# A change to a kernel

A Trainium2 kernel in raw Bass. Each change is traced through the code before it is run; then its result is given, and at the end why.

## The inputs

From the reference program:

~~~python
D_MODEL = 1024
BATCH = 1
SEQ = 512
DEPTH = 1
N_META = 16
EPS = 1e-6
ATT_HEADS = 8
ATT_HEAD_DIM = 64
ATT_WIDTH = ATT_HEADS * ATT_HEAD_DIM
Q_BLOCK = 128
HGRN_HEADS = 8
HGRN_K = 128
HGRN_V = 128
HGRN_KEY_WIDTH = HGRN_HEADS * HGRN_K
HGRN_WIDTH = HGRN_HEADS * HGRN_V
HGRN_CHUNK = 64
N_GROUPS = 4
EXPERTS_PER_GROUP = 8
N_EXPERTS = N_GROUPS * EXPERTS_PER_GROUP
TOP_K = 2
EXPERT_FF = 512
MOE_BLOCK = 128
IN_SIZES = (ATT_WIDTH, ATT_WIDTH, ATT_WIDTH, ATT_HEADS, HGRN_KEY_WIDTH, HGRN_KEY_WIDTH, HGRN_WIDTH, HGRN_WIDTH, D_MODEL, D_MODEL)
IN_WIDTH = sum(IN_SIZES)
D_FF = 2816
FOURIER_GROUPS = 8
FOURIER_GROUP_DIM = 64
D_FOURIER = FOURIER_GROUPS * FOURIER_GROUP_DIM
D_SCONV = 512
SCONV_WIDTH = 3
DN_HEADS = 4
DN_HEAD_DIM = 128
D_DN = DN_HEADS * DN_HEAD_DIM
DN_CONV_WIDTH = 3
CHUNK = 64
N_BRANCH = 3
PROJ_SIZES = (D_FOURIER, 3 * D_SCONV, 3 * D_DN, D_DN, 2 * DN_HEADS, 2 * DN_HEADS, N_BRANCH * D_MODEL)
_drawn_inputs = setup_inputs
def setup_inputs(seed=0):
    out = dict(first_inputs(seed))
    for name, value in second_inputs(seed + 1).items():
        if name != "x":
            out[name + "_2"] = value
    return out
def setup_inputs(seed=0):
    import zlib
    import numpy as np
    out = dict(_drawn_inputs(seed))
    spreads = {}
    factors = {'hgrn_norm_w': 3.416, 'b_router_group': 6.093, 'b_router_expert': 4.662, 'dn_norm_2': 3.91}
    for name, (base, spread) in spreads.items():
        noise = np.random.default_rng([zlib.crc32(name.encode()), seed]).standard_normal(out[name].shape)
        drawn = base * np.exp(spread * noise) if base else spread * noise
        out[name] = jnp.asarray(drawn.astype(out[name].dtype))
    for name, factor in factors.items():
        out[name] = (out[name] * factor).astype(out[name].dtype)
    return out
~~~

## The kernel

This version passes the check below. Parts that the changes do not touch are left out, as marked.

~~~python
from contextlib import ExitStack
import numpy as np
import concourse.bass as bass
from concourse import mybir
F32 = mybir.dt.float32
F32R = mybir.dt.float32r
I32 = mybir.dt.int32
U32 = mybir.dt.uint32
ALU = mybir.AluOpType
ACT = mybir.ActivationFunctionType
AX = mybir.AxisListType.X
MUL, ADD, SUB, MAX = ALU.mult, ALU.add, ALU.subtract, ALU.max
D, NM, S, L = 1024, 16, 512, 528
# ... lines 14 to 33 left out
    at, n = {}, 0
    for name, w in widths.items():
        at[name] = n
# ... lines 37 to 85 left out
    def next(self):
        self.n += 1
        return self.sem
# ... lines 89 to 91 left out
    def at(self, n):
        return self.sem, self.base + n
    def last(self):
        return self.sem, self.base + self.n
class Signals:
    def __init__(self, nc):
        self.nc, self.idle, self.open, self.count = nc, {}, [], 0
    def take(self, engine, name):
        idle = self.idle.setdefault(engine, [])
        if idle:
            sem, base = idle.pop(0)
        else:
            self.count += 1
            sem, base = self.nc.alloc_semaphore(f"{engine}_{name}{self.count}"), 0
        s = Sig(sem, base, engine)
        self.open.append(s)
        return s
    def pe(self, name):
        return self.take("pe", name)
    def dve(self, name):
        return self.take("dve", name)
    def act(self, name):
        return self.take("act", name)
# ... lines 115 to 125 left out
class K:
    def __init__(self, nc, a, out):
        self.nc, self.a, self.out = nc, a, out
        self.P, self.V, self.A, self.G, self.SP = nc.tensor, nc.vector, nc.scalar, nc.gpsimd, nc.sync
        self.sig = Signals(nc)
        self.ps = nc.alloc_psum_tensor("ps", [128, 8, 512], F32).ap()
# ... lines 132 to 142 left out
        self.ident = self.con["id"]
        self.wf, self.wr = sb("wf", [128, 8, 8]), sb("wr", [128, 8, 36])
        self.hT = sb("hT", [128, 8, L])
        self.uT, self.ul = self.both("uT", [128, 8, L])
# ... lines 147 to 153 left out
        at = -(-self.nc.sbuf_base // 32) * 32
        x = st.enter_context(self.nc.sbuf_tensor(name, shape, F32)).ap() if st else self.sb(name, shape)
        return x, self.nc.alloc_sbuf_tensor_at(name + "r", shape, F32R, offset=at).ap()
    def at(self, name, shape, offset, dt=F32):
        return self.nc.alloc_sbuf_tensor_at(name, shape, dt, offset=offset).ap()
    def high(self, st, name):
        self.uh = st.enter_context(self.nc.sbuf_tensor(name, [128, 8, L], F32R)).ap()
    def mm(self, out, lhsT, rhs, start, stop):
        return self.P.matmul(out, lhsT, rhs, start=start, stop=stop, skip_group_check=True)
# ... lines 163 to 171 left out
    def take(self, *banks):
        for value in dict.fromkeys(v for b in banks for v in self.until[b]):
            self.P.wait_ge(*value)
        for b in banks:
            self.until[b] = ()
# ... lines 177 to 193 left out
    def take_back(self, n):
        first = len(self.slots) - n
        self.order = [s for s in self.order if s < first]
        self.idle_landed += [(self.landed[s], self.landings[s]) for s in range(first, first + n)]
    def load(self, src, n, *readers_done):
        s = self.order.pop(0)
        self.order.append(s)
        for value in self.reuse[s]:
            self.SP.wait_ge(*value)
        self.SP.dma_start(self.slots[s][0][:, 0:n], src).then_inc(self.landed[s], 16)
# ... lines 204 to 213 left out
    def join(self, *sigs):
        for eng in (self.P, self.V, self.A, self.G):
            for s in sigs:
                eng.wait_ge(*s.last())
# ... lines 218 to 226 left out
def linear(k, b, w, x, r0, r1, first=None):
    for t in range(len(w)):
        if first:
            k.P.wait_ge(*first.at(t + 1))
# ... lines 231 to 233 left out
def linear3(k, b, w, xh, xl, r0, r1, first=None, at=0):
    wh, wl = w
    n = len(wh)
    for t in range(n):
        if first:
            k.P.wait_ge(*first.at(at + t + 1))
# ... lines 240 to 244 left out
def beside3(k, parts, banks, ws, xh, xl, r0, r1, t):
    ins = []
    k.P.wait_ge(*parts.high.at(t + 1))
# ... lines 248 to 259 left out
class Norm:
# ... lines 261 to 263 left out
        sig = k.sig
        self.square, self.sumsq, self.log, self.root = sig.act("square"), sig.pe("sumsq"), sig.act("log"), sig.act("root")
        self.scaled = sig.dve("scaled")
# ... lines 267 to 294 left out
    def gathered_pe(self):
        k = self.k
        k.take(6, 7)
        k.P.wait_ge(*self.gathered.at(7))
        for j, (c0, c1) in enumerate(split(0, self.n)):
            ins = k.mm(k.ps[:, 6 + j, 0:c1 - c0], k.ones, k.rb[:, c0:c1], True, True)
        ins.then_inc(self.sumsq.next(), 1)
        k.give((6, 7), self.log.at(1))
# ... lines 303 to 312 left out
        k.A.activation(rb, rb, ACT.Exp, scale=-0.5).then_inc(self.root.next(), 1)
    def scale_dve(self, x, w, out, m, *values):
        k = self.k
        after(k.V, *values)
        if m == 0:
            k.V.wait_ge(*self.root.at(1))
        k.V.scalar_tensor_tensor(out=out[:, m, self.r0:L], in0=x[:, m, self.r0:L], scalar=w[m],
                                 in1=k.rb[:, 0:self.n], op0=MUL, op1=MUL).then_inc(self.scaled.next(), 1)
# ... lines 321 to 326 left out
class Entry:
    def __init__(self, k, r0, gains, y, hi, lo, ahead):
        self.k, self.r0, self.n, self.gains, self.W = k, r0, L - r0, gains, ahead
        self.y, self.hi, self.lo = y, hi, lo
        sig = k.sig
# ... lines 332 to 335 left out
    def high_act(self, m, added):
        k, c = self.k, slice(self.r0, L)
        k.A.wait_ge(*added.at(m + 1))
        k.A.activation(self.hi[:, m, c], k.hT[:, m, c], ACT.Copy, scale=self.gains[m]).then_inc(self.parts.high.next(), 1)
    def low_dve(self, m):
        k, c = self.k, slice(self.r0, L)
        k.V.wait_ge(*self.parts.high.at(m + 1))
        k.V.scalar_tensor_tensor(out=self.lo[:, m, c], in0=k.hT[:, m, c], scalar=self.gains[m],
                                 in1=self.hi[:, m, c].bitcast(F32), op0=MUL, op1=SUB).then_inc(self.parts.low.next(), 1)
# ... lines 345 to 372 left out
        k.A.activation(rb, rb, ACT.Exp, scale=-0.5).then_inc(self.root.next(), 1)
class Split:
    def __init__(self, k, name):
        self.k, self.place, self.size, self.before = k, [], [], {}
# ... lines 377 to 389 left out
    def cast_act(self, i):
        if i < len(self.place):
            self.k.A.wait_ge(*self.k.there(self.place[i]))
            self.k.A.copy(self.halves(i)[0], self.part(i)).then_inc(self.cast.next(), 1)
    def rest_dve(self, i):
        if i < len(self.place):
            self.k.V.wait_ge(*self.cast.at(i + 1))
            high, low = self.halves(i)
            self.k.V.tensor_tensor(low, self.part(i), high.bitcast(F32), SUB).then_inc(self.rest.next(), 1)
# ... lines 399 to 403 left out
        self.before[i] = j
# ... lines 405 to 411 left out
class Parts:
    def __init__(self, k, name):
        self.k, self.high, self.low = k, k.sig.act("high" + name), k.sig.dve("low" + name)
    def high_act(self, src, h, *values, scale=1.0):
        after(self.k.A, *values)
        (self.k.A.copy(h, src) if scale == 1.0 else self.k.A.mul(h, src, scale)).then_inc(self.high.next(), 1)
    def low_dve(self, src, h, l, i, *values, scale=1.0):
        V, h = self.k.V, h.bitcast(F32)
        after(V, *values)
        V.wait_ge(*self.high.at(i + 1))
        (V.tensor_tensor(l, src, h, SUB) if scale == 1.0 else V.scalar_tensor_tensor(
            out=l, in0=src, scalar=scale, in1=h, op0=MUL, op1=SUB)).then_inc(self.low.next(), 1)
def setup(k):
# ... lines 425 to 430 left out
    for m in range(4):
        k.SP.dma_start(k.hT[:, 2 * m:2 * m + 2, :], a["hT"][:, 2 * m:2 * m + 2, :]).then_inc(k.ld_h[m].landing(), 16)
# ... lines 433 to 442 left out
    def act(self, W):
        k = self.k
        for m in range(8):
            self.n.square_act(k.hT, m, k.ld_h[m // 2].last())
        W.cast_act(0)
        W.cast_act(1)
        self.n.root_act()
        for m in range(8):
            self.n.high_act(self.parts, m)
    def pe(self):
        for m in range(8):
            self.n.sum_pe(m)
    def dve(self, read, W):
        k = self.k
        W.rest_dve(0)
        W.rest_dve(1)
        for m in range(10):
            if m < 8:
                self.n.scale_dve(k.hT, [k.vec["mix"][:, i:i + 1] for i in range(8)], k.uT, m, k.ld_h[m // 2].last())
            if m >= 2:
                self.n.low_dve(self.parts, m - 2, read.at(m - 1))
class Attention:
# ... lines 465 to 472 left out
        self.prob, self.probT = sb("P", [128, 3, L]), sb("PT", [128, 3, 5, 128])
        self.sm = sb("sm", [128, 3, 4])
        sig = k.sig
# ... lines 476 to 484 left out
        self.W = Split(k, "a")
        k.lend(*k.both("amore", [128, 3, SLOT], st))
        self.bank = {}
# ... lines 488 to 493 left out
    def pe(self):
        k, P = self.k, self.k.P
        P.wait_ge(*k.ld_wf.last())
        self.bank["forget"] = b = k.pair()
        for t in range(8):
            P.wait_ge(*self.norm.scaled.at(t + 1))
            for j, (c0, c1) in enumerate(split(0, L)):
                ins = k.mm(k.ps[0:8, b + j, 0:HF], k.wf[:, t, :], k.uT[:, t, c0:c1], t == 0, t == 7)
            ins.then_inc(self.forget.next(), 1)
        k.give((b, b + 1), self.gate_dve.at(1))
        self.project_pe(0)
        for n in range(len(self.TODO) + 2):
            if n < len(self.TODO):
                if n % 8 == 3 and n < 24:
                    self.project_pe(n // 8 + 1)
                self.score_pe(n)
            if 1 <= n <= len(self.TODO):
                self.turn_pe(n - 1)
            if n >= 2:
                self.value_pe(n - 2)
    def project_pe(self, p):
        k, W = self.k, self.W
# ... lines 516 to 529 left out
        P = k.P
# ... lines 531 to 537 left out
    def score_pe(self, n):
        k, P = self.k, self.k.P
# ... lines 540 to 550 left out
        k.mm(k.ps[:, b + 1, 0:128], k.ident, k.con["tri"], False, True).then_inc(self.score.next(), 1)
        k.give((b, b + 1), self.exp.at(n + 1))
    def turn_pe(self, n):
        k, P = self.k, self.k.P
# ... lines 555 to 562 left out
        k, P = self.k, self.k.P
# ... lines 564 to 576 left out
    def act(self):
        k, A = self.k, self.k.A
# ... lines 579 to 584 left out
        A.activation(f1, f1, ACT.Exp, scale=-1.0).then_inc(g.next(), 1)
        A.wait_ge(*g.last())
        A.activation(f1, f1, ACT.Ln, bias=1.0).then_inc(g.next(), 1)
        self.project_act(0)
        for n in range(len(self.TODO) + 2):
# ... lines 590 to 599 left out
            if 1 <= n <= len(self.TODO):
                m = n - 1
                A.wait_ge(*self.turned.at(m + 1))
                A.copy(self.probT[0:NM, m % 3, 0, :], k.ps[0:NM, self.bank["turn", m] + 1, 0:128]).then_inc(
                    self.turn_act.next(), 1)
            if n >= 2 and (n - 2) % 8 == 7:
                p = (n - 2) // 8
                A.wait_ge(*self.value.at(n - 1))
                A.copy(self.oaT[:, p, :], k.ps[:, 6, :]).then_inc(self.o_out.next(), 1)
    def score_view(self, b, q):
        return self.k.ps[:, b:b + 2, :].rearrange("p a c -> p (a c)")[:, 512 - NM - 128 * q:640]
    def project_act(self, p):
        k, A, i = self.k, self.k.A, p % 2
        W = self.W
# ... lines 614 to 622 left out
        A.copy(two(self.vd), k.wide(self.bank["v", p])).then_inc(self.vd_out.next(), 1)
# ... lines 624 to 626 left out
        A.copy(self.va[0:NM, i, 0, :], k.ps[0:NM, b + 1, 0:128]).then_inc(self.v_out.next(), 1)
    def dve(self):
        k, V = self.k, self.k.V
# ... lines 630 to 669 left out
        k, V, i = self.k, self.k.V, p % 2
# ... lines 671 to 687 left out
        sig = k.sig
        self.prod = sig.pe("bprod")
        self.sigm, self.mixed = sig.act("bsigm"), sig.dve("bmixed")
        self.part, self.chunk, self.bank = {}, {}, {}
    def load(self, W, m):
        k = self.k
        self.W = W
# ... lines 695 to 697 left out
    def pe(self, m, pair):
        k, P = self.k, self.k.P
        wh, wl = self.W.halves_pe(self.part[m])
        self.bank["gate", m] = b = pair()
        for t in range(8):
            for p, (w, x) in enumerate(((wh, k.uh), (wh, k.ul), (wl, k.uh))):
                ins = k.mm(k.ps[:, b, :], w[t], x[:, t, NM:L], t == 0 and p == 0, t == 7 and p == 2)
            if t < 7:
                yield 1
        ins.then_inc(self.W.used.next(), 1)
        k.give((b, b + 1), self.sigm.at(m + 1))
        yield 1
        w = k.chunk(self.chunk[m])
        P.wait_ge(*k.there(self.chunk[m]))
        self.bank["prod", m] = b = pair()
        for t in range(4):
            ins = k.mm(k.ps[:, b, :], w[:, 128 * t:128 * t + 128], self.oaT[:, t, :], t == 0, t == 3)
            if t < 3:
                yield 1
        ins.then_inc(self.prod.next(), 1)
        k.give((b, b + 1), self.mixed.at(m + 1))
    def act(self, m):
        k, A, i = self.k, self.k.A, self.part[m]
        self.W.ahead_act(i)
        for _ in range(7):
            yield 1
        k.table(ACT.Tanh)
        A.wait_ge(*self.W.used.at(i + 1))
        A.activation(self.gt[:, m % 2, :], k.ps[:, self.bank["gate", m], :], ACT.Tanh,
                     scale=0.5).then_inc(self.sigm.next(), 1)
        for _ in range(4):
            yield 1
    def dve(self, m):
        k, V = self.k, self.k.V
        self.W.ahead_dve(self.part[m])
        for _ in range(11):
            yield 1
        V.wait_ge(*self.sigm.at(m + 1))
        V.wait_ge(*self.prod.at(m + 1))
        if m == 0:
            V.wait_ge(*k.spilled.last())
        V.scalar_tensor_tensor(out=k.hT[:, m, NM:L], in0=self.gt[:, m % 2, :], scalar=1.0,
                               in1=k.ps[:, self.bank["prod", m], :], op0=ADD, op1=MUL).then_inc(self.mixed.next(), 1)
# ... lines 741 to 752 left out
class Hgrn:
# ... lines 754 to 764 left out
        sig = k.sig
        self.vd, self.vd_out, self.vturn = k.sq[:, 1, :], sig.act("hvd"), sig.pe("hvturn")
        self.lvl, self.diag = sig.pe("hlevel"), sig.pe("hdiag")
        self.kturn, self.kv, self.o_pe, self.sum = sig.pe("hkturn"), sig.pe("hkv"), sig.pe("ho"), sig.pe("hsum")
# ... lines 769 to 778 left out
        self.W, self.part = W, part
        self.bank = {}
# ... lines 781 to 802 left out
    def pe(self):
        fill = Fill()
        for h in range(10):
            fill.rest += ([self.project_pe(h)] if h < 8 else []) + [self.branch.pe(m, self.pair) for m in BESIDE[h]]
            for n in range(8 if h else 0):
                if h < 9:
                    self.level_pe(h - 1, n)
                fill(STEPS[h][0])
                if h >= 2:
                    self.output_pe(h - 2, n)
                fill(STEPS[h][1])
            fill(1000)
    def product_pe(self, n, h, r0, free):
        k, W = self.k, self.W
        wh, wl = W.halves_pe(self.part[n, h])
        self.bank[n, h] = b = self.pair()
# ... lines 819 to 828 left out
        k, P = self.k, self.k.P
# ... lines 830 to 841 left out
        k, P, i = self.k, self.k.P, h % 2
# ... lines 843 to 866 left out
    def output_pe(self, h, beat):
        k, P, i, i3 = self.k, self.k.P, h % 2, h % 3
# ... lines 869 to 887 left out
        if beat == 6:
            self.bank["sum", h] = b = self.row()
            P.wait_ge(*self.o_sq.at(h + 1))
            k.mm(k.ps[:, b, :], k.ones, k.sq[:, 0, 0:S], True, True).then_inc(self.sum.next(), 1)
            k.give((b,), self.o_log.at(h + 1))
    def act(self):
        A, lbv = self.k.A, self.lbv
        self.k.table(ACT.Exp)
        A.wait_ge(*self.lb.at(3))
        A.activation(lbv[:, 1, :], lbv[:, 1, :], ACT.Exp).then_inc(self.lbe.next(), 1)
        A.activation(lbv[:, 2, :], lbv[:, 2, :], ACT.Exp).then_inc(self.lbe.next(), 1)
        fill = Fill()
        for h in range(10):
            fill.rest += ([self.project_act(h)] if h < 8 else []) + [self.branch.act(m) for m in BESIDE[h]]
            for n in range(8 if h else 0):
                if h == 9 and n in (4, 5):
                    self.ahead.cast_act(n - 4)
                if h < 9:
                    self.level_act(h - 1, n)
                if h >= 2:
                    self.output_act(h - 2, n)
                fill(STEPS[h][0])
                if h < 9 and n == 7:
                    self.turn_act(h - 1)
                fill(STEPS[h][1])
            fill(1000)
# ... lines 914 to 921 left out
    def project_act(self, h):
        k, A, i, i3 = self.k, self.k.A, h % 2, h % 3
# ... lines 924 to 938 left out
        A.copy(two(self.vd), k.wide(self.bank["v", h])).then_inc(self.vd_out.next(), 1)
# ... lines 940 to 946 left out
        A.copy(self.vv[0:NM, i3, 0, :], k.ps[0:NM, b + 1, 0:128]).then_inc(self.v_out.next(), 1)
        yield 1
    def level_act(self, h, n):
        A, i = self.k.A, h % 2
# ... lines 951 to 962 left out
    def turn_act(self, h):
        k, A, i = self.k, self.k.A, h % 2
        A.wait_ge(*self.kturn.at(h + 1))
        A.copy(self.kdt[:, i, 1:5, :].rearrange("p a c -> p (a c)"), k.ps[:, 4, :])
        A.copy(self.kdt[0:NM, i, 0, :], k.ps[0:NM, 5, 0:128]).then_inc(self.kdt_out.next(), 1)
    def output_act(self, h, n):
        k, A, i = self.k, self.k.A, h % 2
# ... lines 970 to 972 left out
        if n == 7:
            k.table(ACT.Ln)
            A.wait_ge(*self.sum.at(h + 1))
# ... lines 976 to 978 left out
            A.activation(rb, k.ps[:, self.bank["sum", h], :], ACT.Ln, bias=k.eps[:, 0:1], scale=1.0 / 128).then_inc(
# ... lines 980 to 983 left out
        k, V = self.k, self.k.V
# ... lines 985 to 1014 left out
        k, V, W, i = self.k, self.k.V, self.W, h % 2
# ... lines 1016 to 1041 left out
        k, V, i = self.k, self.k.V, h % 2
# ... lines 1043 to 1093 left out
        k, V, i, i3 = self.k, self.k.V, h % 2, h % 3
# ... lines 1095 to 1114 left out
class MixOut:
    def __init__(self, k, st, oh, oh_at, gt, nrm, W):
        self.k, self.oh, self.oh_at, self.gt, self.nrm, self.W = k, oh, oh_at, gt, nrm, W
# ... lines 1118 to 1120 left out
        sig = k.sig
# ... lines 1122 to 1125 left out
        self.bank = {}
    def product_pe(self, i, xh, xl, r0, first, free):
        k = self.k
        w = self.W.halves_pe(i)
        self.bank[i] = b = k.pair()
        linear3(k, b, w, tiles(xh, 8), tiles(xl, 8), r0, r0 + S, first).then_inc(self.W.used.next(), 1)
        k.give((b, b + 1), free)
    def pe(self):
        k = self.k
        for m in range(8):
            self.product_pe(2 * m, k.uh, k.ul, NM, None, self.sigm.at(m + 1))
            self.product_pe(2 * m + 1, self.oH, self.oL, 0, None if m else self.po.low, self.gated.at(m + 1))
        for m in range(8):
            self.product_pe(16 + m, k.uh, k.ul, NM, None if m else self.pm.low, self.h_out.at(m + 1))
        k.P.wait_ge(*k.ld_wr.last())
        self.lg_bank = b = k.pair()
        for m in range(0, 4, 2):
            self.logits_pe(m)
        self.nrm.gathered_pe()
        for m in range(4, 8, 2):
            self.logits_pe(m)
        k.give((b, b + 1), self.lg_out.at(2))
# ... lines 1148 to 1159 left out
        k, A, W = self.k, self.k.A, self.W
# ... lines 1161 to 1182 left out
        k, V, W = self.k, self.k.V, self.W
# ... lines 1184 to 1215 left out
def block1(k):
    loads = [k.ld_vec, k.ld_con, k.ld_wf, k.ld_wr]
    with ExitStack() as st:
        k.high(st, "buh")
        oaT = st.enter_context(k.nc.sbuf_tensor("oaT", [128, 4, S], F32)).ap()
        with ExitStack() as st2:
            first = FirstNorm(k)
# ... lines 1223 to 1265 left out
class Route:
    def __init__(self, k, st, mix, nxt):
        self.k, self.mix, self.norm, self.nxt = k, mix, mix.nrm, nxt
# ... lines 1269 to 1282 left out
        self.xT, self.hT = sb("exT", [128, 2, 8, 64]), sb("ehT", [128, 2, 4, 64])
# ... lines 1284 to 1286 left out
        sig = k.sig
# ... lines 1288 to 1292 left out
        self.summed = sig.dve("rsummed")
# ... lines 1294 to 1297 left out
        self.bank = {}
    def pe(self):
        k, P = self.k, self.k.P
# ... lines 1301 to 1318 left out
        P.wait_ge(*self.summed.at(4))
# ... lines 1320 to 1346 left out
        A, ps, b = self.k.A, self.k.ps, self.bank["row", i]
# ... lines 1348 to 1351 left out
    def act(self):
        k, A = self.k, self.k.A
        self.norm.root_act()
        A.wait_ge(*self.tturn.at(1))
        A.copy(self.rt, k.ps[:, self.bank["lturn"] + 1, 0:4]).then_inc(self.rooted.next(), 1)
        A.wait_ge(*self.rooted.at(1))
        self.row_act(0)
        gd = self.g4[:, 2, :]
        k.table(ACT.Exp)
        A.wait_ge(*self.gdiff.at(1))
        A.activation(gd, gd, ACT.Exp).then_inc(self.gexp.next(), 1)
        self.row_act(1)
        self.row_act(2)
        v2 = self.s[:, 5, 0:4]
        A.wait_ge(*self.vdiff.at(1))
        A.activation(v2, v2, ACT.Exp).then_inc(self.vexp.next(), 1)
        self.row_act(3)
# ... lines 1369 to 1375 left out
        V, s, m = self.k.V, self.step, self.s[:, 3, 0:4]
# ... lines 1377 to 1382 left out
    def dve(self):
        k, V, mix, iota = self.k, self.k.V, self.mix, self.k.con["io"]
        for j in range(8):
            V.tensor_scalar(self.row[:, 64 * j:64 * j + 64], iota, 64.0 * j, None, ADD)
        V.tensor_scalar(self.io, iota, -1.0, 64.0, MUL, ADD).then_inc(self.step.next(), 1)
        V.wait_ge(*self.norm.root.at(1))
        for h, lgT in enumerate((self.lgT, self.lgT2)):
            V.wait_ge(*mix.logits.at(7 + h))
            p = slice(64 * h, 64 * h + 36)
            V.tensor_tensor(lgT, k.ps[p, mix.lg_bank, :], k.rb[p, 0:S], MUL).then_inc(self.lg_out.next(), 1)
        self.choose_dve()
        self.place_dve()
    def choose_dve(self):
        k, V, s = self.k, self.k.V, self.step
# ... lines 1397 to 1428 left out
        V.scalar_tensor_tensor(out=ee, in0=oh[:, 0], scalar=-BIG, in1=ee, op0=MUL, op1=ADD).then_inc(s.next(), 1)
# ... lines 1430 to 1446 left out
        V.tensor_copy(self.pre[:, 0, :], e2[:, 0, :]).then_inc(self.summed.next(), 1)
        for i in range(1, 4):
            V.wait_ge(*self.summed.last())
            V.tensor_tensor(self.pre[:, i, :], self.pre[:, i - 1, :], e2[:, i, :], ADD).then_inc(self.summed.next(), 1)
        self.expert_dve()
    def expert_dve(self):
        k, V, s = self.k, self.k.V, self.step
# ... lines 1454 to 1458 left out
    def place_dve(self):
        k, V, s = self.k, self.k.V, self.step
        oh, iota, b = self.oh, k.con["io"], self.bank["rank"]
        f = lambda j: self.s[:, j, :]
        nob, end = self.nb[:, 1, :], self.nb[:, 2, :]
# ... lines 1464 to 1479 left out
        V.tensor_tensor_scan(end, k.ones[:, 0:32], nob, 0.0, MUL, ADD).then_inc(s.next(), 1)
# ... lines 1481 to 1483 left out
        V.tensor_tensor(nob, end, nob, SUB).then_inc(s.next(), 1)
# ... lines 1485 to 1488 left out
        V.scalar_tensor_tensor(out=f(6), in0=f(9), scalar=-64.0, in1=f(6), op0=MUL, op1=ADD).then_inc(s.next(), 1)
# ... lines 1490 to 1496 left out
        V.scalar_tensor_tensor(out=f(11), in0=f(11), scalar=NE - 1.0, in1=f(7), op0=ADD, op1=SUB).then_inc(s.next(), 1)
        V.wait_ge(*s.last())
        V.scalar_tensor_tensor(out=f(10), in0=f(9), scalar=1.0, in1=f(11), op0=ALU.min, op1=MUL).then_inc(s.next(), 1)
# ... lines 1500 to 1524 left out
        V.tensor_copy(self.ov[:, 0:1], end[0:1, 31:32]).then_inc(self.blocks.next(), 1)
class Experts:
    def __init__(self, k, st, route, more, free, nxt, ahead):
        self.nxt, self.ahead = nxt, ahead
# ... lines 1529 to 1532 left out
        self.xT, self.hT, self.ac = route.xT, route.hT, route.ac
# ... lines 1534 to 1538 left out
        sig = k.sig
# ... lines 1540 to 1542 left out
        self.x_out, self.silu, self.y_act, self.high = sig.act("exout"), sig.act("silu"), sig.act("ey"), sig.act("eyhigh")
        self.prod, self.h_out, self.y_dve, self.low = sig.dve("eprod"), sig.dve("ehout"), sig.dve("ey"), sig.dve("eylow")
        self.ones, self.added = sig.dve("eones"), sig.dve("eadded")
# ... lines 1546 to 1566 left out
    def pe(self):
        self.rows_pe(0)
        for e in range(NE + 1):
            if e < NE:
                self.product_pe("in", e, self.xT[:, e % 2], self.chunk_in(e), 4, self.x_out.at(e + 1), self.into,
                                self.steps(e), self.prod.at(e + 1))
                if e == 0:
                    self.nxt.meta_pe()
            else:
                for n in self.steps(e)[0:3]:
                    self.to_pe(n)
            if e + 1 < NE:
                self.rows_pe(e + 1)
            if e:
                self.turn_pe(e - 1)
                for n in self.steps(e)[3:]:
                    self.to_pe(n)
                self.product_pe("out", e - 1, self.hT[:, (e - 1) % 2], self.chunk_out(e - 1), 2, self.h_out.at(e),
                                self.outof, (), self.y_act.at(e), self.y_dve.at(e))
# ... lines 1586 to 1628 left out
    def act(self):
        k, A = self.k, self.k.A
        self.rows_act(0)
        for e in range(NE + 1):
# ... lines 1633 to 1646 left out
            if e:
# ... lines 1648 to 1651 left out
                A.copy(self.yb[q % 2][p:p + 64, 0:512], k.ps[0:64, self.bank("out", e - 1), :]).then_inc(
                    self.y_act.next(), 1)
                if p:
                    A.wait_ge(*self.y_dve.at(e))
                    A.wait_ge(*self.y_act.at(e))
                    A.copy(self.yh[q % 2], self.yb[q % 2]).then_inc(self.high.next(), 1)
    def rows_act(self, e):
        k, A = self.k, self.k.A
# ... lines 1660 to 1662 left out
        A.copy(self.xT[:, e % 2].rearrange("p a c -> p (a c)"), k.ps[:, self.bank("x", e), :]).then_inc(
            self.x_out.next(), 1)
    def dve(self):
        k, V = self.k, self.k.V
        gates, pair = self.route.gates, self.route.pair
        for e in range(NE + 1):
# ... lines 1669 to 1686 left out
            if e:
# ... lines 1688 to 1691 left out
                if p:
                    V.tensor_scalar(self.to[:, q % 2, :], self.route.row, pair[:, q:q + 1], None, ALU.is_equal).then_inc(
                        self.ones.next(), 1)
                    V.wait_ge(*self.high.at(q + 1))
                    V.tensor_tensor(self.yl[q % 2], self.yb[q % 2], self.yh[q % 2].bitcast(F32), SUB).then_inc(
                        self.low.next(), 1)
    def add_dve(self, n):
        k, h = self.k, self.k.hT[:, n % 8, NM:L]
        k.V.wait_ge(*self.comb.at(n + 1))
        if n >= 8:
            k.V.wait_ge(*self.added.at(n - 7))
        k.V.tensor_tensor(h, h, k.ps[:, self.bank("to", n), :], ADD).then_inc(self.added.next(), 1)
# ... lines 1704 to 1717 left out
class Overflow:
    def __init__(self, k, st, route):
# ... lines 1720 to 1723 left out
        self.hT, self.yb = sb("ovhT", [128, 4, 64]), sb("ovy", [64, D])
# ... lines 1725 to 1727 left out
        self.picked, self.moved, self.gated, self.summed = sem("picked"), sem("moved"), sem("gated"), sem("summed")
        self.silu, self.got, self.spread = sem("silu"), sem("got"), sem("spread")
        self.there = [sem(f"weights{c}") for c in range(6)]
    def run(self, count, *before):
        k, nc = self.k, self.k.nc
        with nc.If(count > 0):
            k.join(*before)
            for s in before:
                k.SP.wait_ge(*s.last())
            with nc.Fori(0, NOV) as j:
                with nc.If(j < count):
                    e = k.SP.value_load(self.ov[0:1, bass.ds(j + 1, 1)], min_val=0, max_val=NE - 1)
# ... lines 1740 to 1748 left out
                    for s in (self.turned, self.into, self.outof, self.picked, self.moved, self.gated, self.summed,
# ... lines 1750 to 1752 left out
    def sp(self, e):
        k, SP = self.k, self.k.SP
        for c in range(4):
            SP.dma_start(self.wo[:, c, :], k.a["w_ein"][bass.ds(e, 1), c].rearrange("a p m -> (a p) m")).then_inc(
                self.there[c].landing(), 16)
        for c in range(2):
            SP.wait_ge(*self.into.at(c + 1))
            SP.dma_start(self.wo[:, c, :], k.a["w_eout"][bass.ds(e, 1), c].rearrange("a p m -> (a p) m")).then_inc(
# ... lines 1761 to 1767 left out
    def pe(self):
        k, P = self.k, self.k.P
# ... lines 1770 to 1793 left out
        P.wait_ge(*self.summed.at(2))
# ... lines 1795 to 1797 left out
    def act(self):
        k, A = self.k, self.k.A
        A.wait_ge(*self.into.at(4))
        A.activation(self.hb[:, 0, :], k.ps[0:64, 1, :], ACT.Silu).then_inc(self.silu.next(), 1)
    def dve(self, j):
# ... lines 1803 to 1816 left out
        for c in range(2):
            V.tensor_copy(self.yb[:, 512 * c:512 * c + 512], k.ps[0:64, 4 + c, :]).then_inc(self.summed.next(), 1)
# ... lines 1819 to 1822 left out
        ins.then_inc(self.summed.next(), 1)
class BlockEnd:
    def __init__(self, k):
# ... lines 1826 to 1836 left out
        self.sigs = [self.small, self.gathered, self.scale_h, self.mhigh, self.mlow, self.msum, self.mlog, self.mroot,
                     self.square, self.sumsq, self.log, self.root, self.mean, self.rlog, self.rroot, self.rsum,
                     self.parts.high, self.parts.low, k.ld_m2]
# ... lines 1840 to 1851 left out
    def meta_pe(self):
        k = self.k
        k.take(7)
# ... lines 1855 to 1866 left out
    def act(self, added, W):
        k, A = self.k, self.k.A
        k.table(ACT.Ln)
        A.wait_ge(*self.small.at(6))
        A.copy(k.uh[:, :, 0:NM], self.um).then_inc(self.mhigh.next(), 1)
        for m in range(8):
            A.wait_ge(*added.at(4 * NE - 7 + m))
            A.activation(k.uh[:, m, NM:L], k.hT[:, m, NM:L], ACT.Copy, scale=k.fin[:, 1, m:m + 1]).then_inc(
                self.parts.high.next(), 1)
            if m == 3:
                W.cast_act(3)
            if m >= 3:
                self.square_act(m - 3)
        for m in range(5, 8):
            self.square_act(m)
# ... lines 1882 to 1884 left out
    def dve(self, exp, W):
# ... lines 1886 to 1888 left out
        add = lambda m: exp.add_dve(4 * NE - 8 + m)
# ... lines 1890 to 1898 left out
        W.rest_dve(3)
# ... lines 1900 to 1908 left out
    def low_dve(self, m):
        k = self.k
        k.V.wait_ge(*self.parts.high.at(m + 1))
        k.V.scalar_tensor_tensor(out=self.lo[:, m, NM:L], in0=k.hT[:, m, NM:L], scalar=k.fin[:, 1, m:m + 1],
                                 in1=k.uh[:, m, NM:L].bitcast(F32), op0=MUL, op1=SUB).then_inc(self.parts.low.next(), 1)
    def pe(self, exp):
        self.exp = exp
        for m in range(6):
            exp.to_pe(4 * NE - 8 + m)
# ... lines 1918 to 1922 left out
    def sum_pe(self):
        k = self.k
        k.take(6)
# ... lines 1926 to 1958 left out
def experts(k, mix, free, kept):
    W = Split(k, "f1")
    end = BlockEnd(k)
    with ExitStack() as st:
        route = Route(k, st, mix, end)
        end.constants_dve()
# ... lines 1965 to 1968 left out
        with ExitStack() as st2:
            exp = Experts(k, st2, route, 10, free, end, W)
            k.join(*route.rows)
# ... lines 1972 to 1974 left out
            for eng in (k.P, k.V, k.A, k.G, k.SP):
# ... lines 1976 to 1984 left out
    k.high(k.st, "uh")
    end.pe(exp)
    end.act(exp.added, W)
    end.dve(exp, W)
    k.sig.close(kept + end.sigs + W.sigs + [exp.comb])
    return end, W, [s.last() for s in exp.sigs]
# ... lines 1991 to 1993 left out
class Ffn:
    NT = [8, 8, 6]
    def __init__(self, k, st, name, r0, norm, W, w_fi, w_fo, gain1, nxt, free):
        self.k, self.r0, self.norm, self.w_fi, self.w_fo = k, r0, norm, w_fi, w_fo
        self.gain1, self.nxt = gain1, nxt
# ... lines 1999 to 2002 left out
        self.sg = sb("fsg", [128, 2, L])
        self.W = W
        k.lend(*k.both("fmore" + name, [128, 3, SLOT], st), *free, last=True)
        self.post = Norm(k, r0, True)
        self.ph = Parts(k, "fh")
        self.silu, self.prod = k.sig.act("fsilu"), k.sig.dve("fprod")
# ... lines 2009 to 2014 stand in the diff
        return 24 * g + 2 * j
    def out(self, g, m):
        return 24 * g + 2 * self.NT[g] + m
    def acc(self, b):
# ... lines 2019 to 2021 left out
    def sp(self):
        k, W = self.k, self.W
        for g in range(3):
            for j in range(self.NT[g]):
# ... lines 2026 to 2028 left out
            n = 128 * self.NT[g]
# ... lines 2030 to 2050 left out
    def fourth_pe(self):
# ... lines 2052 to 2063 left out
        for j in (1, 0):
            k.take(b + j)
# ... lines 2066 to 2071 left out
    def pe(self):
# ... lines 2073 to 2076 left out
        for g in range(3):
            nt = self.NT[g]
# ... lines 2079 to 2087 left out
            for m in range(8):
                i = self.out(g, m)
                w = self.W.halves_pe(i)
                self.bank[i] = b = k.pair(4 if g < 2 else 3)
                hs = [(8 * g + x) % 10 for x in range(nt)]
                linear3(k, b, w, [self.hh[:, x, :] for x in hs], [self.hl[:, x, :] for x in hs],
                        r0, L, None if m else self.ph.low, 8 * g).then_inc(self.W.used.next(), 1)
# ... lines 2095 to 2101 stand in the diff
        for g in range(3):
            for j in range(self.NT[g]):
                i, n = self.place(g, j), 8 * g + j
                W.ahead_act(i, 3)
                k.table(ACT.Silu)
                k.A.wait_ge(*self.rooted.at(n + 1))
                s = self.sg[:, n % 2, r0:L]
                k.A.activation(s, s, ACT.Silu).then_inc(self.silu.next(), 1)
                self.ph.high_act(s, self.hh[:, n % 10, r0:L], self.prod.at(n + 1))
            for m in range(8):
# ... lines 2112 to 2114 left out
                if g == 2 and m:
                    self.post.square_act(k.uT, m - 1, self.y.at(16 + m))
                    if nxt and m >= 6:
                        nxt.W.cast_act(m - 6)
        self.post.square_act(k.uT, 7, self.y.at(24))
        if nxt:
            nxt.W.cast_act(2)
        self.post.root_act()
        if nxt:
            for m in range(8):
                nxt.high_act(m, self.added)
# ... lines 2126 to 2131 stand in the diff
        for g in range(3):
            for j in range(self.NT[g]):
                i, n = self.place(g, j), 8 * g + j
                W.ahead_dve(i)
                s = self.sg[:, n % 2, r0:L]
# ... lines 2137 to 2143 left out
                V.wait_ge(*self.silu.at(n + 1))
                V.tensor_tensor(self.row(s), self.acc(self.bank[i + 1]), self.row(s), MUL).then_inc(self.mixed.next(), 1)
                V.wait_ge(*self.mixed.last())
                V.tensor_tensor(self.row(s), self.row(s), rb, MUL).then_inc(self.prod.next(), 1)
# ... lines 2148 to 2153 stand in the diff
                if nxt and g == 2 and m == 7:
                    nxt.W.rest_dve(0)
                V.wait_ge(*W.used.at(i + 1))
                dst, src = self.row(y[:, m, r0:L]), self.acc(self.bank[i])
                if g == 0:
                    V.tensor_copy(dst, src).then_inc(self.y.next(), 1)
                else:
                    V.wait_ge(*self.y.at(8 * g - 7 + m))
                    V.tensor_tensor(dst, src, dst, ADD).then_inc(self.y.next(), 1)
# ... lines 2163 to 2171 stand in the diff
            if nxt and m:
                nxt.low_dve(m - 1)
        if nxt:
            nxt.low_dve(7)
            nxt.W.rest_dve(3)
            for m in range(1, 8):
                nxt.gather_dve(m)
    def add_dve(self, m):
        k, V, r0 = self.k, self.k.V, self.r0
        h = k.hT[:, m, r0:L]
        V.wait_ge(*self.post.scaled.at(m + 1))
        V.scalar_tensor_tensor(out=h, in0=k.uT[:, m, r0:L], scalar=0.5, in1=h, op0=MUL, op1=ADD).then_inc(
            self.added.next(), 1)
# ... lines 2185 to 2191 stand in the diff
def ffn(k, name, r0, norm, W, g1, nxt, kept, free, ahead=None):
    with ExitStack() as st:
        f = Ffn(k, st, name, r0, norm, W, "w_fi" + name, "w_fo" + name, gain(k, g1), nxt, free)
        f.sp()
        if ahead:
            ahead()
        f.pe()
        f.act()
# ... lines 2200 to 2206 stand in the diff
    return f
def conv_dve(V, out, xb, w, step, *values):
    after(V, *values)
    V.tensor_scalar(out, xb[:, 0:L], w[0], None, MUL).then_inc(step.next(), 1)
    V.wait_ge(*step.last())
# ... lines 2212 to 2299 left out
class ConvFourier:
    def __init__(self, k, st, norm, gains, sc, fo, dec):
# ... lines 2302 to 2316 left out
        self.scaled = sig.dve("scaled")
# ... lines 2318 to 2384 left out
    def act(self):
        k, A = self.k, self.k.A
        W = self.W
        for j in range(4):
# ... lines 2389 to 2393 left out
            A.copy(two(self.uf[:, i, 0:L]), k.wide(self.bank[j, 3])).then_inc(self.f_out.next(), 1)
# ... lines 2395 to 2398 left out
            A.copy(two(self.bt[:, i]), k.wide(self.bank[j, 0])).then_inc(self.b_out.next(), 1)
            W.ahead_act(part[1])
            A.wait_ge(*W.used.at(part[1] + 1))
            A.copy(two(self.ct[:, i]), k.wide(self.bank[j, 1])).then_inc(self.c_out.next(), 1)
# ... lines 2403 to 2412 left out
            for m in (2 * j, 2 * j + 1):
                self.parts.high_act(k.uT[:, m, :], k.uh[:, m, :], self.scaled.at(m + 1))
        for j in range(4):
# ... lines 2416 to 2418 left out
            A.copy(self.cq[:, j % 2, :], k.ps[:, self.bank["big", j] + 1, 0:LF]).then_inc(self.q_out.next(), 1)
    def dve(self):
# ... lines 2421 to 2425 left out
        for j in range(4):
# ... lines 2427 to 2470 left out
            for m in (2 * j, 2 * j + 1):
                V.scalar_tensor_tensor(out=k.uT[:, m, :], in0=k.hT[:, m, :], scalar=self.gains[m], in1=rb, op0=MUL,
                                       op1=MUL).then_inc(self.scaled.next(), 1)
                if j:
                    self.parts.low_dve(k.uT[:, m - 2, :], k.uh[:, m - 2, :], k.ul[:, m - 2, :], m - 2)
# ... lines 2476 to 2532 left out
    def pe(self, m, pair):
        k, c = self.k, self.chunk[m]
        yield from self.gate_pe("f", m, pair, self.sigm.at(3 * m + 1))
        yield from self.gate_pe("s", m, pair, self.sigm.at(3 * m + 2))
        w = k.chunk(c)
        k.P.wait_ge(*k.there(c))
        yield from self.out_pe("F", m, tiles(kt(w[:, 0:512], 4), 4), self.fo, 0, pair, self.f_out.at(m + 1))
        yield from self.out_pe("S", m, tiles(kt(w[:, 512:1024], 4), 4), self.sc, NM, pair, self.s_mul.at(m + 1))
        yield from self.gate_pe("d", m, pair, self.sigm.at(3 * m + 3))
# ... lines 2542 to 2602 left out
class DeltaNet:
# ... lines 2604 to 2681 left out
    def at(self, x, d, n):
        return x[:, d, C2 * n:C2 * n + C2]
# ... lines 2684 to 2691 left out
    def pe(self):
        k, P = self.k, self.k.P
        fill = Fill()
        fill.rest.append(self.project_pe(0))
        fill(1000)
        P.wait_ge(*self.lv_there.at(16))
        for h in range(4):
            fill.rest += self.stream(h, self.z_pe, lambda m: self.gates.pe(m, self.beside), self.project_pe)
            self.prepare_pe(h, fill)
            self.decay_pe(h, fill)
            for m in range(1, 7):
                self.invert_pe(h, m, fill)
            for d in range(2):
                self.solve_pe(h, d)
                fill(2)
            for step in range(NC2):
                for d in range(2):
                    self.step_pe(h, step, d, fill)
            self.finish_pe(h, fill)
            fill(1000)
# ... lines 2712 to 2877 left out
    def act(self):
        k, A = self.k, self.k.A
        A.dma_start(self.lv.rearrange("p a b c -> p (a b c)"), k.a["lv2"]).then_inc(self.lv_there.landing(), 16)
        fill = Fill()
        fill.rest.append(self.project_act(0))
        fill(1000)
        for h in range(4):
            fill.rest += self.stream(h, self.z_act, self.gates.act, self.project_act)
            self.prepare_act(h, fill)
            self.decay_act(h, fill)
            for m in range(1, 7):
                self.invert_act(h, m, fill)
            for d in range(2):
                self.solve_act(h, d)
                fill(2)
            for step in range(NC2):
                for d in range(2):
                    self.step_act(h, step, d, fill)
            self.finish_act(h, fill)
            fill(1000)
# ... lines 2898 to 2910 left out
    def row_act(self, n, h, x):
        k, A = self.k, self.k.A
        A.wait_ge(*self.W.used.at(self.weights[n, h] + 1))
        A.copy(two(self.xb[:, x, 1:L + 1]), k.wide(self.bank[n, h])).then_inc(self.x_out.next(), 1)
# ... lines 2915 to 2971 left out
    def prepare_act(self, h, fill):
# ... lines 2973 to 2979 left out
        A.copy(two(self.KK[:, 0, :]), self.row(self.bank["kk", h, 0])).then_inc(self.kk_out.next(), 1)
        fill(4)
    def decay_act(self, h, fill):
# ... lines 2983 to 2993 left out
        for d in range(2):
            fill(5)
            A.wait_ge(*self.turn0.at(2 * h + d + 1))
            A.copy(two(self.T[:, d, :]), self.row(self.bank["t", h, 0, d])).then_inc(self.t_out.next(), 1)
    def invert_act(self, h, m, fill):
        k, A = self.k, self.k.A
        for d in range(2):
# ... lines 3001 to 3004 left out
            A.copy(two(self.P1[:, d, :]), self.row(self.bank["mm1", h, m, d])).then_inc(self.p1_out.next(), 1)
        fill(3)
        for d in range(2 if m < 6 else 0):
# ... lines 3008 to 3010 left out
            A.copy(two(self.T[:, d, :]), self.row(self.bank["t", h, m, d])).then_inc(self.t_out.next(), 1)
    def solve_act(self, h, d):
# ... lines 3013 to 3018 left out
        A.copy(two(self.wT[:, d, :]), k.wide(self.bank["w", h, d])).then_inc(self.w_out.next(), 1)
    def step_act(self, h, step, d, fill):
# ... lines 3021 to 3025 left out
        if step < 3:
            A.wait_ge(*self.o_pe.at(12 * h + 2 * step + d + 1))
            A.copy(self.of[:, C2 * n:C2 * n + C2], k.ps[:, self.bank["o", h, step, d], 0:C2]).then_inc(
# ... lines 3029 to 3220 left out
class MixerEnd:
# ... lines 3222 to 3275 left out
    def act(self):
# ... lines 3277 to 3281 left out
        for m in range(8):
            W.ahead_act(m)
            if m % 2:
                A.wait_ge(*W.used.at(m + 1))
                A.copy(y[:, m, NM:L], k.ps[:, self.bank["o", m], :]).then_inc(self.y_act.next(), 1)
# ... lines 3287 to 3337 left out
    def add_dve(self, m):
        k, V = self.k, self.k.V
        V.wait_ge(*self.post.scaled.at(m + 1))
        if m == 0:
            V.wait_ge(*self.h_back.at(16))
        h = k.hT[:, m, NM:L]
        V.tensor_tensor(h, h, self.gb[:, m, NM:L], ADD).then_inc(self.added.next(), 1)
def mixer(k, norm, nxt, kept):
    with ExitStack() as st:
# ... lines 3347 to 3370 left out
        end = MixerEnd(k, st, dn, gates, net, gain(k, 3), nxt)
# ... lines 3372 to 3455 left out
def program(nc, a, out):
# ... lines 3457 to 3470 left out
    for s in f.sent:
        k.SP.wait_ge(*s.last())
# ... lines 3473 to 3484 left out
~~~

## The check

Each version is built for the chip and then run in the instruction-level simulator with its race detector on. The run must end, and the outputs must be finite and agree with the reference within bounds. A version can fail by a data race, a semaphore race, a deadlock, NaN or inf, wrong values, a read of memory that it has not written, or a refusal by the build. The simulator fills memory that was never written with NaN and refuses most reads of bytes that still belong to an earlier tile.

## Change 1, to the kernel above

~~~diff
--- before.py
+++ after.py
@@ -2009,6 +2009,8 @@
         self.rooted, self.mixed = k.sig.dve("frooted"), k.sig.dve("fmixed")
         self.y, self.added = k.sig.dve("fy"), k.sig.dve("fadded")
         self.sent = [k.sig.dma(f"out{m}") for m in range(8)] if nxt is None else []
+        self.halved, self.joined, self.summed = k.sig.dve("fhalved"), k.sig.pe("fjoined"), k.sig.act("fsummed")
+        self.half = self.sg[:, 0, 0:128]
         self.sigs = [self.added] if nxt is None else [self.added, nxt.parts.low, nxt.gathered, nxt.square]
         self.bank = {}
     def place(self, g, j):
@@ -2095,7 +2097,27 @@
                 k.give((b, b + 1), self.y.at(8 * g + m + 1))
                 if g == 0 and m == 2 and r0 == 0:
                     self.norm.mean_pe()
+        if self.nxt is not None:
+            self.post.gathered_pe()
+            return
+        first = [self.bank[self.out(2, m)] + j for m in (5, 6, 7) for j in range(2)]
+        self.end = [b for b in first if b < 6][0:4]
+        for m in range(3):
+            self.keep_pe(m)
         self.post.gathered_pe()
+        self.keep_pe(3)
+        for m in range(4):
+            k.P.wait_ge(*self.halved.at(1))
+            k.P.wait_ge(*self.post.scaled.at(m + 1))
+            k.mm(k.ps[:, self.end[m], 0:S], self.half, k.uT[:, m, NM:L], False, True).then_inc(self.joined.next(), 1)
+    def keep_pe(self, m):
+        k, b = self.k, self.end[m]
+        k.take(b)
+        k.mm(k.ps[:, b, 0:S], k.ident, k.hT[:, m, NM:L], True, False)
+    def sum_act(self, m):
+        k = self.k
+        k.A.wait_ge(*self.joined.at(m + 1))
+        k.A.copy(k.hT[:, m, NM:L], k.ps[:, self.end[m], 0:S]).then_inc(self.summed.next(), 1)
     def act(self):
         k, r0, W, nxt = self.k, self.r0, self.W, self.nxt
         self.norm.root_act()
@@ -2126,6 +2148,9 @@
                 nxt.square_act(m)
                 if m == 5:
                     nxt.W.cast_act(3)
+        else:
+            for m in range(4):
+                self.sum_act(m)
     def dve(self):
         k, r0, V, W, y, nxt = self.k, self.r0, self.k.V, self.W, self.k.uT, self.nxt
         rb = self.row(k.rb[:, 0:L - r0])
@@ -2148,6 +2173,9 @@
                 self.ph.low_dve(s, self.hh[:, n % 10, r0:L], self.hl[:, n % 10, r0:L], n)
                 if g == 1 and r0 == 0:
                     self.norm.late_dve(j)
+            if nxt is None and g == 2:
+                V.wait_ge(*self.ph.high.at(sum(self.NT)))
+                V.tensor_scalar(self.half, k.ident, 0.5, None, MUL).then_inc(self.halved.next(), 1)
             for m in range(8):
                 i = self.out(g, m)
                 W.ahead_dve(i)
@@ -2163,9 +2191,16 @@
                     if g == 2 and m >= 2:
                         self.post.gather_dve(m - 1)
         self.post.gather_dve(7)
-        if nxt:
-            nxt.W.rest_dve(1)
-            nxt.W.rest_dve(2)
+        if nxt is None:
+            for m in range(8):
+                self.post.scale_dve(y, self.gain1, y, m, self.y.at(17 + m))
+                if m == 6:
+                    self.add_dve(4)
+            for m in range(5, 8):
+                self.add_dve(m)
+            return
+        nxt.W.rest_dve(1)
+        nxt.W.rest_dve(2)
         for m in range(8):
             self.post.scale_dve(y, self.gain1, y, m, self.y.at(17 + m))
             self.add_dve(m)
@@ -2185,7 +2220,7 @@
     def out_sp(self):
         k, SP = self.k, self.k.SP
         for m in range(8):
-            SP.wait_ge(*self.added.at(m + 1))
+            SP.wait_ge(*(self.summed.at(m + 1) if m < 4 else self.added.at(m - 3)))
             SP.dma_start(k.out[:, m, :], k.hT[:, m, NM:L]).then_inc(self.sent[m].landing(), 16)
 def gain(k, j):
     return [k.vec["g"][:, 8 * j + i:8 * j + i + 1] for i in range(8)]
@@ -2200,7 +2235,7 @@
         f.dve()
         if nxt is None:
             f.out_sp()
-            k.join(f.added)
+            k.join(f.added, f.summed)
         else:
             k.G.wait_ge(*f.y.last())
     k.sig.close(kept + f.sent + (nxt.sigs + nxt.W.sigs if nxt else []))
~~~

### Trace

1. The hunks in order.
- `Ffn.__init__`: new signals `halved` (dve), `joined` (pe), `summed` (act). `half` is a view of `sg` slot 0, columns 0:128.
- `pe`: with `nxt` set, `gathered_pe` and return. Otherwise `end` is four banks; four `keep_pe` matmuls (ident × hT, start) surround `gathered_pe`; four half × uT matmuls (stop) increment `joined`.
- `sum_act`: copies bank `end[m]` to `hT[:, m, NM:L]` and increments `summed`.
- `act`: an `else` branch with four `sum_act`.
- `dve`: at g = 2 writes `half`. With `nxt` None the tail does eight scales and `add_dve` for m = 4..7 only.
- `out_sp`: waits on `summed` for m < 4, and on `added.at(m - 3)` otherwise.
- `ffn`: the join adds `summed`.

2. Which banks does `end` hold? `self.out(2, m)` is 48 + 12 + m, so the keys are 65, 66, 67. In-product keys reach only 24·2 + 2·5 + 1 = 59, so nothing overwrites these entries. They are set by three consecutive `k.pair(4 if g < 2 else 3)` calls. The body of `pair` is left out; the argument 3, the two banks given per call and banks 6, 7 being reserved for `gathered_pe` fit three pairs in 0..5. `first` then lists six banks, and the first four are the pairs of m = 5 and m = 6. The filter `b < 6` keeps 6 and 7 out in any case.

3. Can `keep_pe` overwrite a bank that DVE still reads? After each out product the code runs `k.give((b, b + 1), self.y.at(8 * g + m + 1))`: for m = 5 the value is 22, for m = 6 it is 23. `keep_pe` calls `k.take(b)`, which waits on `until[b]`. So `end[0]` and `end[1]` wait for y ≥ 22, `end[2]` and `end[3]` for y ≥ 23. The y increment sits on the DVE add that reads the bank. While DVE reads the m = 7 pair, PE writes only the others; the Trainium skill's PSUM page makes a collision a matter of the same bank and quadrant.

4. Does the split accumulation survive? Each `keep_pe` uses start=True on its own 2 KiB bank, 512 fp32 columns, which is exactly a bank. The PSUM page says that such a matmul clears the written bits of that bank only and sets those of its own columns. `gathered_pe` starts its group in bank 6, not in `end`. The later matmul with start=False therefore adds to hT in each bank. The four groups share no bank, and `skip_group_check=True` is passed by `mm`.

5. Are the operands legal? `half` is [128,128] of `sg`; `ident` is `con["id"]`, already an operand beside `con["tri"]`. `uT` comes from `both`, whose first result is the F32 tensor and whose second is the F32R view `ul`. `hT` is made by `sb`, as `uT` is through `both`, and `both` shows F32 for the tensor. The matmul writes PSUM, ACT reads PSUM and writes SBUF, and the `tensor_scalar` is SBUF to SBUF on DVE with an immediate. NM:L is 16:528, 512 columns, equal to 0:S.

6. Is `sg` slot 0 free when `half` is written? The 22 rows use slot n % 2, so slot 0 was last used by n = 20 and slot 1 by n = 21. The readers of n = 20 are `ph.high_act` on ACT and `ph.low_dve` on DVE. DVE waits `self.ph.high.at(sum(self.NT))`, 22, so ACT has finished both. The `low_dve` for n = 20 precedes row 21's mixing, whose completion DVE waits for through `self.mixed.last()`; DVE is a strict FIFO. PE reads `hh` and `hl`, not `sg`, in the out products. No later row writes the slot, and PE waits `halved.at(1)` before reading it.

7. Are hT and uT ready for PE? `hT[:, m]` was last changed by the preceding adds. ACT's `high_act` waits `added.at(m + 1)`, and PE waits `parts.high.at(t + 1)` in `beside3` before its products, so the hT writes are ordered before `keep_pe`. For uT, `scale_dve` increments `scaled` once per m and writes in place; PE waits `scaled.at(m + 1)`, whose writer is exactly tile m. No later DVE instruction writes `uT[:, m]`: the adds write hT.

8. Can ACT's overwrite of hT race? It waits `joined.at(m + 1)`, carried by the second matmul into that bank. The Trainium skill's TensorE page says that matmuls start and complete in program order, so the ident matmul that read hT[m] is finished too. DVE's earlier reads of hT for the low parts are ordered through the PE products that consumed those parts. DVE's remaining adds touch m = 4..7 only.

9. Is there a cycle? PE, after its products, waits y 22 and 23 and then `gathered.at(7)`. DVE produces y 17..24 and the gather with no dependence on `joined` or on the keeps; its early `half` needs only high 22. ACT squares all eight tiles, then `root_act` needs `sumsq`, which PE issues after three keeps. DVE scales after `root`. PE's fourth keep needs y 23, already reached, and its final matmuls need scaled 1..4. ACT's sums come after `root_act`. The chain is y → gather → sumsq → root → scaled → joined → summed, with no return edge.

10. DVE tail by hand: scales 0..6, then `add_dve(4)` waiting scaled 5, then scale 7, then adds 5, 6, 7 waiting 6, 7, 8. `added` becomes 1, 2, 3, 4 for tiles 4..7. In `out_sp`, m = 4 waits 1 and m = 7 waits 4. `summed` becomes 1..4 for tiles 0..3, and m = 0 waits 1, m = 3 waits 4. Both counts match.

11. What did the removed path contain? The old tail with `nxt` None did the same eight scales and eight adds; the `nxt` calls are skipped there. For `nxt` set, `rest_dve(1)` and `rest_dve(2)` still come before the loop. The `else` in `act` follows `if nxt:`, so only the last FFN issues the sums. `f.pe()` runs before `f.act()`, so `self.end` exists by then.

12. Values: the bank holds 1·hT + 0.5·uT in fp32, the old expression; the identity's zeros multiply finite data. At the close `k.join(f.added, f.summed)` covers ACT's copies, and `summed.last()` implies `joined` and the read of `half`. The unused signals of an earlier FFN stay at count 0. The body of `close` and the semaphore total are left out.

13. Weighing: no step ends in a fault. The riskiest new access is the reuse of the m = 5 and 6 banks and of `sg` slot 0; `k.take(b)` closes the first and the wait for high 22 closes the second. What remains open is the unseen `pair` and `close`. The forecast is that the version passes.

Verdict before the run: it passes the check (chance of passing: 87 in 100).

### Result

The version passed the check.

## Why change 1 passed

A near version deadlocked:

~~~text
DeadlockException: Deadlock detected!
simulate(): machine quiescent with 11 timeline(s) still parked — deadlock:
  The program has branches, so an instruction said to be still to come may never run.
  Core 0: DVE is stuck at I-24784 (TensorScalarPtr, kernel.py:2178): act_casth41 (Sem147) is 103 and must be >= 105. Everything found on this core that adds to it has run; ACT I-24380 (TensorCopy, kernel.py:417) is the last in program order.
  Core 0: SP is stuck at I-24867 (DMACopy, kernel.py:2224): act_o26 (Sem129) is 40 and must be >= 41. ACT I-24421 (TensorCopy, kernel.py:2120) would add 1, but comes 20 instructions after I-24387, where ACT is stuck; 3 more instructions would add to it.
[cut]
~~~

From that version to this one:

~~~diff
--- before.py
+++ after.py
@@ -2175,5 +2175,5 @@
                     self.norm.late_dve(j)
             if nxt is None and g == 2:
-                V.wait_ge(*self.ph.high.at(24))
+                V.wait_ge(*self.ph.high.at(sum(self.NT)))
                 V.tensor_scalar(self.half, k.ident, 0.5, None, MUL).then_inc(self.halved.next(), 1)
             for m in range(8):
~~~

The near version breaks it at the new DVE wait before `half` is written into slot 0 of `sg`. In the passing version it is `V.wait_ge(*self.ph.high.at(sum(self.NT)))`. With `NT = [8, 8, 6]` that is 22. `ph.high` gets one increment per `self.ph.high_act(...)`, 8 + 8 + 6 = 22 in all, so the wait can be met. It is also already met: `self.ph.low_dve(s, ..., n)` for n = 21 contains `V.wait_ge(*self.high.at(i + 1))`, again 22.

The near version asked for `at(24)`, which nothing supplies. Its message says DVE is stuck at I-24784 (TensorScalarPtr) with `act_casth41` at 103, needing 105, though everything that adds to it has run. The gap of 2 is 24 − 22, and 103 − 22 gives base 81. SP is then parked on 41 with 40 present; the named ACT copy and three more fit the four copies of `sum_act`. ACT is itself parked earlier, likely on a value DVE never reaches, though the printed part does not name that wait.

The rule, from code and message: a wait threshold may not exceed the increments that will be made.

The trace in hindsight. The forecast was right. Steps 6 and 9 decided it: step 6 set the wait at 22 with 22 rows, and step 9 found no return edge from `joined` to what DVE needs. Step 6 leaves out that `low_dve` for n = 21 already waits for high 22, so the new wait adds no ordering of its own. Step 2's bank cycle rests on the left-out body of `pair`, and step 12 on `close`. The pass settles both for the simulator only; a run on a chip is not run.

To carry over. When a change adds a wait on a per-row counter, add up the increments over the real loop counts (here 8 + 8 + 6) and compare the sum with the threshold, because uneven groups make a round number like 24 unreachable.
